# A change to a kernel

A Trainium2 kernel in raw Bass. Each change is traced through the code before it is run; then its result is given, and at the end why.

## The inputs

From the reference program:

~~~python
D_MODEL = 1024
BATCH = 1
SEQ = 1024
DEPTH = 2
DEC_BATCH = 8
DEC_SEQ = 8
PAST_LEN = 256
PAGE_SIZE = 128
N_A_LAYERS = DEPTH // 2
N_B_LAYERS = DEPTH - N_A_LAYERS
D_FF = 4 * D_MODEL
EPS = 1e-6
A_HEADS = 8
A_DK = D_MODEL // A_HEADS
A_DV = D_MODEL // A_HEADS
A_QK_W = A_HEADS * A_DK
A_V_W = A_HEADS * A_DV
A_CONV = 4
A_CHUNK = 64
A_CONV_W = 2 * A_QK_W + A_V_W
A_IN_W = A_CONV_W + A_V_W + 2 * A_HEADS
B_HEADS = 8
B_HD = D_MODEL // (2 * B_HEADS)
B_QK_W = B_HEADS * 2 * B_HD
B_V_W = B_HEADS * 2 * B_HD
ROPE_THETA = 500000.0
ROT_DIM = B_HD // 4
Q_BLOCK = 128
kernel_name = "yoco_gdn_diffattn_step"
~~~

## The kernel

This version passes the check below. Parts that the changes do not touch are left out, as marked.

~~~python
import math
import numpy as np
import concourse.bass as bass
from concourse import mybir
F32 = mybir.dt.float32
F32R = mybir.dt.float32r
BF16 = mybir.dt.bfloat16
I32 = mybir.dt.int32
ALU = mybir.AluOpType
ACT = mybir.ActivationFunctionType
AX = mybir.AxisListType
ds = bass.ds
P = 128
D = 1024
KC = D // P
SEQ = 1024
NB, NQ = 8, 8
NS = NB * NQ
T = SEQ + NS
GRP = 364
TP = 3 * GRP
WIDTH = [GRP, GRP, T - 2 * GRP]
H = 8
# ... lines 24 to 26 left out
TAPS = 4
CONVW = 3 * D
U = SEQ // P + 1
UW = U * P
NG = 3
GW = 3 * P
LV = 7
HB = P // 2
B_HD = 64
# ... lines 36 to 41 left out
NEG = -1e30
def causal_mask():
    j, i = np.arange(P)[:, None], np.arange(P)[None, :]
    prompt = (i >= j).astype(np.float32)
    sample = ((i >= j) & (i // NQ == j // NQ)).astype(np.float32)
    return np.stack([prompt, prompt, prompt, sample], 1)
def level_masks():
    j, i = (np.arange(P) % HB)[:, None], np.arange(HB)[None, :]
    out = []
    for l in range(LV - 1):
        b = 1 << l
        out.append(-((i // (2 * b) == j // (2 * b)) & (i % (2 * b) >= b) & (j % (2 * b) < b)).astype(np.float32))
    out.append((i == j).astype(np.float32))
    return np.stack(out, 1)
# ... lines 56 to 67 left out
        self.sem, self.per = nc.alloc_semaphore(name), per
    def at(self, i, k=None):
        v = i * self.per + (self.per if k is None else k)
        return max(v, 0) if isinstance(v, int) else v
class Slab:
    def __init__(self, n0, per=0, j=0):
        self.args = (n0, per, j)
        self.slot = n0 % 2
        self.n = n0 + per * j
        self.half = n0 // 2 + (per // 2) * j
# ... lines 78 to 80 left out
def program(nc, x_prompt, x_sample, cache_k, cache_v, page_table, state_delta, state_conv,
# ... lines 82 to 87 left out
    class Region:
        def __init__(self, at):
            self.at = at
        def tensor(self, name, shape, dt=F32):
            size = int(np.prod(shape[1:])) * (2 if dt == BF16 else 4)
            t = nc.alloc_sbuf_tensor_at(name, shape, dt, offset=base + self.at)
            self.at += (size + 31) // 32 * 32
            assert self.at <= top, (name, self.at, top)
            return t
    mem = Region(0)
# ... lines 98 to 101 left out
    RAW = [mem.tensor(f"w_raw{s}", [P, KC, P]) for s in range(2)]
# ... lines 103 to 105 left out
    IDENT = mem.tensor("ident", [P, P])
    ONES = mem.tensor("ones", [P, P])
    PAR = mem.tensor("params", [P, 44])
    cw_at = mem.at
    CW = mem.tensor("conv_w", [P, TAPS, 3, H])
    LAM = mem.tensor("lam", [P, 2])
# ... lines 112 to 115 left out
    PS = nc.alloc_psum_tensor("ps", [P, 8, 512], F32)
# ... lines 117 to 121 left out
    def load_slab(sp, s, src, wide=False):
        dst = RAW[s.slot][:, :, :]
        if wide:
            dst = dst.rearrange("p (k a) c -> p k (a c)", a=2)
        sp.wait_ge(w_lo.sem, w_lo.at(s.n - 2))
        sp.dma_start(dst, src).then_inc(w_dma[s.slot], 16)
# ... lines 128 to 134 left out
    def hi_slab(act, s):
        act.wait_ge(w_scaled.sem, w_scaled.at(s.n))
        act.wait_ge(w_used.sem, w_used.at(s.n - 2))
        nc.scalar.activation(WH[s.slot][:, :, :], RAW[s.slot][:, :, :], ACT.Copy).then_inc(w_hi.sem, 1)
    def lo_slab(dve, s):
        dve.wait_ge(w_hi.sem, w_hi.at(s.n))
        nc.vector.tensor_tensor(WL[s.slot][:, :, :], RAW[s.slot][:, :, :], WH[s.slot][:, :, :].bitcast(F32),
                                ALU.subtract).then_inc(w_lo.sem, 1)
# ... lines 143 to 156 left out
    block_stack = block_cm.__enter__()
    mem = Region(work_at)
# ... lines 159 to 165 stand in the diff
    SSC = mem.tensor("sum_sq_token", [P, U])
    DIAG = [mem.tensor(f"diag{i}", [P, P]) for i in range(2)]
    SQ0 = mem.tensor("sq_token", [P, D])
    keep = Region(top - 12288)
    INC = keep.tensor("inc", [P, 4, P])
    LMASK = keep.tensor("level_masks", [P, LV, HB])
    BM = keep.tensor("batch_mask", [NS, NB])
    SCT = keep.tensor("state_conv_t", [P, 3, H, NB, TAPS - 1])
    HSA = keep.tensor("head_scalars_all", [P, H, 6, U])
    HS = keep.tensor("head_scalars", [P, 6, U])
    E8A = keep.tensor("sample_decay_all", [P, H, NB])
    E8 = keep.tensor("sample_decay", [P, NB])
    CWH = keep.tensor("conv_w_head", [P, TAPS, 3])
    TAIL = keep.tensor("conv_tail", [P, 3, 27])
    TAILT = keep.tensor("conv_tail_t", [27, 3, P])
    c_in = nc.alloc_semaphore("constants_in")
    r_in = nc.alloc_semaphore("rows_in")
    x_in = [nc.alloc_semaphore(f"x_in{i}") for i in range(4)]
    s_tr = Steps(nc, "start_transposed")
    s_cp = Steps(nc, "start_copied")
    t_tr = Steps(nc, "xy_transposed")
    t_hi = Steps(nc, "x_hi_and_y_copied_by_scalar")
    t_lo = Steps(nc, "x_lo_and_y_copied_by_vector")
    t_ss = Steps(nc, "x_sum_sq")
    t_dg = Steps(nc, "x_diag")
    t_bc = Steps(nc, "x_sum_bcast")
    l_dv = Steps(nc, "lam_vector")
# ... lines 193 to 236 stand in the diff
                mm = nc.tensor.transpose(PS[:, b + k // 4, (k % 4) * P:(k % 4) * P + w],
                                         XIN[t % 4][0:w, k * P:(k + 1) * P], IDENT[0:w, 0:w])
# ... lines 239 to 257 stand in the diff
        nc.tensor.matmul(PS[:, t // 4, (t % 4) * P:(t % 4) * P + w], ONES[0:w, :], DIAG[t % 2][0:w, 0:w],
                         start=True, stop=True).then_inc(t_bc.sem, 1)
    def exp_ln_set():
        nc.scalar.preload_act_table_set("natural_log_exp_and_others")
    def start_scalar(act):
# ... lines 263 to 269 stand in the diff
            nc.scalar.activation(SQ0[0:w, :], XIN[t % 4][0:w, :], ACT.Square,
                                 accum_out=SSC[0:w, t:t + 1]).then_inc(t_ss.sem, 1)
            act.wait_ge(t_tr.sem, t_tr.at(t))
            b = 4 + 2 * (t % 2)
            for half in range(2):
# ... lines 275 to 299 stand in the diff
            dve.wait_ge(t_bc.sem, t_bc.at(t - 2))
            nc.vector.tensor_scalar(DIAG[t % 2][0:w, 0:w], IDENT[0:w, 0:w], SSC[0:w, t:t + 1], None,
                                    ALU.mult).then_inc(t_dg.sem, 1)
            dve.wait_ge(t_hi.sem, t_hi.at(t))
            b = 4 + 2 * (t % 2)
            for half in range(2):
                c = (slice(None), slice(4 * half, 4 * half + 4), slice(t * P, t * P + w))
# ... lines 307 to 313 stand in the diff
        dve.wait_ge(l_ac.sem, l_ac.at(0))
        nc.vector.tensor_tensor(LSC[:, 6:7], LSC[:, 3:4], LSC[:, 2:3], ALU.subtract).then_inc(l_dv.sem, 1)
# ... lines 316 to 321 stand in the diff
    QKV = [mem.tensor(f"{n}_t", [P, UW]) for n in "qkv"]
    ZS = mem.tensor("z_silu", [P, TP])
    QD = mem.tensor("q_decayed", [P, UW])
    a_lt = mem.at
    LT = mem.tensor("lower_t", [P, U, HB])
    LX = mem.tensor("lower_cross_t", [HB, U, HB])
    a_at = mem.at
# ... lines 329 to 332 left out
    UI = mem.tensor("inverse_t", [P, U, P])
    a_y = mem.at
    YY = mem.tensor("half_product", [P, U, HB])
    mem.at = a_y + UW * 4
    ATT = mem.tensor("attn_t", [P, U, P])
    a_k = mem.at
    KB = mem.tensor("k_scaled", [P, U, P])
    KD = mem.tensor("k_decayed", [P, U, P])
# ... lines 341 to 346 left out
    assert mem.at <= top - 12288, (mem.at, top - 12288)
    SB8 = Region(a_lt).tensor("state_sample", [P, NB, P])
    SQ = Region(a_at).tensor("squares", [P, TP])
    WT = Region(a_t).tensor("w_t", [P, U, P])
    DT = Region(a_u).tensor("decay_t", [P, UW])
# ... lines 352 to 358 stand in the diff
    BAF = mem.tensor("ba_features", [P, TP])
    BA = mem.tensor("ba", [P, U, 16])
    GT = [mem.tensor(f"gate{i}", [P, H, U]) for i in range(4)]
    ADT = mem.tensor("a_log_dt", [P, 2, H])
# ... lines 363 to 427 stand in the diff
        act.wait_ge(g_act.sem, g_act.at(2))
        nc.scalar.activation(GT[2][:, :, :], GT[2][:, :, :], ACT.Exp, scale=-1.0).then_inc(g_act.sem, 1)
# ... lines 430 to 436 stand in the diff
        nc.scalar.activation(HSA[:, :, 5, :], PS[:, 6, 0:U * H].rearrange("p (u h) -> p h u", h=H),
# ... lines 438 to 463 stand in the diff
        dve.wait_ge(g_act.sem, g_act.at(5))
        step(nc.vector.tensor_scalar(GT[0][:, :, :], GT[0][:, :, :], 1.0, None, ALU.add))
        step(nc.vector.reciprocal(HSA[:, :, 1, :], GT[0][:, :, :]))
        step(nc.vector.scalar_tensor_tensor(GT[2][:, :, :], GT[1][:, :, :], 0.0, GT[2][:, :, :], ALU.max, ALU.add))
        step(nc.vector.tensor_tensor(GT[2][:, :, :], GT[2][:, :, :],
                                     ADT[:, 0, :].unsqueeze(2).to_broadcast([P, H, U]), ALU.mult))
        step(nc.vector.tensor_scalar(HSA[:, :, 0, :], GT[2][:, :, :], -1.0, None, ALU.mult))
        nc.vector.memset(HSA[NS:P, :, 0, U - 1:U], 0.0)
# ... lines 472 to 490 stand in the diff
    a_cv = Steps(nc, "conv_taps", TAPS)
# ... lines 492 to 553 left out
    TI, UC = TU[:, 0], TU[:, 1]
# ... lines 555 to 557 left out
    def load_in(sp, g, s):
        load_slab(sp, in_slab(g, s), w_in_a[0, :, ds(s * D + g * P, P)].rearrange("(k p) c -> p k c", p=P))
# ... lines 560 to 564 left out
    def next_head_loads(sp, g):
        if isinstance(g, int) and g == H - 1:
            proj_a.first_loads(sp)
        else:
# ... lines 569 to 575 stand in the diff
        tails_out(sp, 0)
    def delta_sync(sp, h, g):
        if g is not None:
            load_in(sp, g, 2)
# ... lines 580 to 583 left out
        if g is not None:
            load_in(sp, g, 3)
# ... lines 586 to 673 left out
    def delta_levels_tensor(pe, h):
        def half(r):
            L, G = r // 3 + 1, r % 3
# ... lines 677 to 695 left out
        def join(r):
            L, G = r // 3 + 1, r % 3
# ... lines 698 to 758 left out
    def scan_sample_u(pe, h):
        pe.wait_ge(d_uc.sem, d_uc.at(h, U - 1))
        pe.wait_ge(d_si, 16 * h + 16)
        last = U - 1
# ... lines 763 to 766 left out
        mm = nc.tensor.matmul(PS[:, 3, 0:NS], VB[:, last, :], UI[:, last, 0:NS], start=False, stop=True,
                              skip_group_check=True)
        mm.then_inc(d_pu.sem, 1)
    def scan_sample_o(pe, h):
        last = U - 1
        pe.wait_ge(d_uc.sem, d_uc.at(h, U))
        pe.wait_ge(d_oc.sem, d_oc.at(h, U - 1))
        nc.tensor.transpose(PS[:, 4, 0:P], U8T[:, :], IDENT[:, :]).then_inc(d_pu.sem, 1)
# ... lines 775 to 779 left out
        mm = nc.tensor.matmul(PS[:, 3, 0:NS], U8[:, :], ATT[0:NS, last, 0:NS], start=False, stop=True,
                              skip_group_check=True)
        mm.then_inc(d_po.sem, 1)
    def scan_sample_state(pe, h):
        last = U - 1
# ... lines 785 to 790 left out
    def first_products(pe, n):
        for b in range(3):
            pe.wait_ge(a_ev.sem, a_ev.at(n.n, b + 1) - 4)
            for t, (w, x) in enumerate(((WH, XH), (WH, XL), (WL, XH))):
                nc.tensor.matmul(PS[:, b, 0:GRP], w[n.slot][:, 0, :], x[:, 0, b * GRP:(b + 1) * GRP],
                                 start=t == 0, stop=False)
    def delta_first_window_tensor(pe):
        for s in range(4):
            n = in_slab(0, s)
            pe.wait_ge(w_lo.sem, w_lo.at(n.n))
# ... lines 801 to 806 stand in the diff
                    tail_tensor(pe, 0)
# ... lines 808 to 881 left out
    def delta_main_scalar(act, h, slab):
        act.wait_ge(d_pu.sem, d_pu.at(h, 0))
        for G in range(NG):
            act.wait_ge(d_df.sem, d_df.at(h, G + 1))
            for x in range(3):
                u = 3 * G + x
                ins = nc.scalar.activation(DB[:, cols(u)], DT[:, cols(u)], ACT.Exp, bias=HS[:, 0, u:u + 1])
# ... lines 889 to 895 left out
        for G in range(NG):
# ... lines 897 to 901 left out
            for x in range(3):
                u = 3 * G + x
                ins = nc.scalar.activation(KD[:, u, :], PS[:, G, cols(x)], ACT.Copy, scale=HS[:, 4, u:u + 1])
            ins.then_inc(d_vk.sem, 1)
        for r in range(NR):
            L, G = r // 3 + 1, r % 3
# ... lines 908 to 915 left out
            rows = slice(0, P) if L < LV - 1 else half_rows(1)
            nc.scalar.activation(gc(YY, G, n)[rows], PS[rows, G, 0:n * HB], ACT.Copy).then_inc(d_yc.sem, 1)
            if L == LV - 1:
                for v in range(2):
                    q = half_rows(v)
                    ins = nc.scalar.activation(g3(UI, G)[q, :, hcols(v)], UC[q, 3 * G:3 * G + 3, :], ACT.Copy)
                ins.then_inc(d_dc.sem, 1)
        for G in range(NG):
            act.wait_ge(d_pw.sem, d_pw.at(h, G + 1))
            act.wait_ge(d_py.sem, d_py.at(h))
            nc.scalar.activation(g3(WT, G), b3(G), ACT.Copy, scale=-1.0).then_inc(d_wc.sem, 1)
    def u_scalar(act, h, t):
# ... lines 928 to 932 left out
        nc.scalar.activation(UU[t % 2][:, :], PS[:, 3, 0:P], ACT.Copy, scale=HS[:, 1, t:t + 1]).then_inc(d_uc.sem, 1)
    def sample_u_t_scalar(act, h):
        act.wait_ge(d_pu.sem, d_pu.at(h, U))
        nc.scalar.activation(U8T[:, :], PS[:, 3, 0:P], ACT.Copy).then_inc(d_uc.sem, 1)
    def sample_u_scalar(act, h):
        act.wait_ge(d_pu.sem, d_pu.at(h))
        nc.scalar.activation(U8[:, :], PS[0:NS, 4, 0:P], ACT.Copy, scale=HS[0:NS, 1, U - 1:U]).then_inc(d_uc.sem, 1)
    def o_scalar(act, h, t):
# ... lines 941 to 943 left out
        w = tile_width(t)
# ... lines 945 to 951 stand in the diff
                exp_ln_set()
            elif s == 2:
                act.wait_ge(a_si.sem, a_si.at(0, 1))
                norm_square(act, q_sq, QKV[0][:, 0:TP])
# ... lines 956 to 1030 left out
    def delta_main_vector(dve, h, slab):
        dve.wait_ge(d_pu.sem, d_pu.at(h, 0))
        def differences(G):
            dve.wait_ge(d_pg.sem, d_pg.at(h, G + 1))
            for x in range(3):
                u = 3 * G + x
                ins = nc.vector.tensor_scalar(DT[:, cols(u)], PS[:, G, cols(x)], HS[:, 2, u:u + 1], 0.0,
# ... lines 1038 to 1065 left out
        for r in range(NR):
            L, G = r // 3 + 1, r % 3
# ... lines 1068 to 1112 left out
    def conv_tap(dve, h, g, s, w):
        i = 3 * g + s
        if w == 0:
            dve.wait_ge(a_ev.sem, a_ev.at(4 * g + s))
            if s == 0 and h is not None:
                dve.wait_ge(d_kk.sem, d_kk.at(h))
                dve.wait_ge(d_tk.sem, d_tk.at(h))
        else:
            dve.wait_ge(a_cv.sem, a_cv.at(i, w))
        for out, src in ((QKV[s][:, 0:SEQ], RP[s % 2][:, w:w + SEQ]),
                         (QKV[s][:, SEQ:T].rearrange("p (b q) -> p b q", b=NB), RS[s % 2][:, :, w:w + NQ])):
            if w == 0:
                ins = nc.vector.tensor_scalar(out, src, CWH[:, w, s:s + 1], None, ALU.mult)
            else:
                ins = nc.vector.scalar_tensor_tensor(out, src, CWH[:, w, s:s + 1], out, ALU.mult, ALU.add)
        ins.then_inc(a_cv.sem, 1)
    def evacuate(dve, g, s):
        n = in_slab(g, s).n
        if s == 3:
            dve.wait_ge(o_mu.sem, o_mu.at(g - 1, 1))
            dve.wait_ge(w_used.sem, w_used.at(n))
            for b in range(3):
                c = slice(b * GRP, (b + 1) * GRP)
                nc.vector.tensor_tensor(ZS[:, c], PS[:, b, 0:GRP], RSTD[:, c], ALU.mult).then_inc(a_ev.sem, 1 + b // 2)
            return
        p, q = RP[s % 2], RS[s % 2]
        o = TAPS - 1
        if s == 2:
            dve.wait_ge(a_cv.sem, a_cv.at(3 * g))
        else:
            dve.wait_ge(a_cv.sem, a_cv.at(3 * g - 1))
        nc.vector.tensor_copy(q[:, :, 0:o], SCT[:, s, ds(g, 1), :, :].rearrange("p a b w -> p (a b) w"))
        dve.wait_ge(w_used.sem, w_used.at(n))
        for b in range(2):
            nc.vector.tensor_tensor(p[:, o + b * GRP:o + (b + 1) * GRP], PS[:, b, 0:GRP], RSTD[:, b * GRP:(b + 1) * GRP],
                                    ALU.mult).then_inc(a_ev.sem, 1)
        r = SEQ - 2 * GRP
        nc.vector.tensor_tensor(p[:, o + 2 * GRP:o + SEQ], PS[:, 2, 0:r], RSTD[:, 2 * GRP:SEQ], ALU.mult)
        nc.vector.tensor_tensor(q[:, :, o:o + NQ], PS[:, 2, r:r + NS].rearrange("p (b q) -> p b q", b=NB),
                                RSTD[:, SEQ:T].rearrange("p (b q) -> p b q", b=NB), ALU.mult).then_inc(a_ev.sem, 1)
        dve.wait_ge(a_ev.sem, a_ev.at(n, 3))
        nc.vector.tensor_copy(TAIL[:, s, 0:o], p[:, SEQ:SEQ + o])
        nc.vector.tensor_copy(TAIL[:, s, o:o + NB * o].rearrange("p (b w) -> p b w", b=NB),
                              q[:, :, NQ:NQ + o]).then_inc(a_ev.sem, 1)
    def evacuate_q(dve, g, b):
# ... lines 1158 to 1172 left out
        nc.vector.tensor_tensor(q[:, :, o:o + NQ], PS[:, bank, r:r + NS].rearrange("p (b q) -> p b q", b=NB),
                                RSTD[:, SEQ:T].rearrange("p (b q) -> p b q", b=NB), ALU.mult).then_inc(a_ev.sem, 1)
# ... lines 1175 to 1177 left out
        nc.vector.tensor_copy(TAIL[:, 0, o:o + NB * o].rearrange("p (b w) -> p b w", b=NB),
                              q[:, :, NQ:NQ + o]).then_inc(a_ev.sem, 1)
    def qk_normed(dve, g, s):
        dve.wait_ge(q_ln.sem, q_ln.at(2 * g + s))
        src = QKV[s][:, 0:TP]
        nc.vector.scalar_tensor_tensor(src, src, DH ** -0.5 if s == 0 else 1.0, RN[:, :], ALU.mult,
                                       ALU.mult).then_inc(q_mu.sem, 1)
    def conv_weights(dve, g):
        dve.wait_ge(a_cv.sem, a_cv.at(3 * g - 1))
        nc.vector.tensor_copy(CWH[:, :, :], CW[:, :, :, ds(g, 1)].rearrange("p w s a -> p w (s a)")).then_inc(a_cw.sem, 1)
        dve.wait_ge(a_cw.sem, a_cw.at(g))
    def head_scalars(dve, g):
        nc.vector.tensor_scalar(E8[:, :], E8A[:, ds(g, 1), :].rearrange("p a b -> p (a b)"), 1.0, None, ALU.mult)
# ... lines 1191 to 1205 stand in the diff
                head_scalars(dve, 0)
            evacuate(dve, 0, s)
        qk_normed(dve, 0, 1)
    def gate_o(dve, h, step):
        o = MIX[:, ds(h, 1), :].rearrange("p a c -> p (a c)")
        if step == 0:
# ... lines 1212 to 1253 left out
    def delta_main_gpsimd(pool, h):
        pool.wait_ge(d_pu.sem, d_pu.at(h, 0))
        for L in range(LV - 1):
            for G in range(NG):
# ... lines 1258 to 1269 left out
                if L == 3:
                    m = 0 if G < 2 else 1
                    nc.gpsimd.tensor_tensor(g3(ATT, G), g3(ATT, G), INC[:, m:m + 3, :], ALU.mult).then_inc(d_am.sem, 1)
                nc.gpsimd.tensor_tensor(AT[:, L % 3, 3 * G:3 * G + n, :], g3(LT, G, n),
                                        LMASK[:, L:L + 1, :].to_broadcast([P, n, HB]), ALU.mult).then_inc(d_at.sem, 1)
# ... lines 1275 to 1284 left out
    def delta_window_gpsimd(pool, h, g):
# ... lines 1286 to 1291 left out
        nc.gpsimd.tensor_tensor(UZ[:, :, :], U8[:, :].unsqueeze(1).to_broadcast([NS, NB, P]),
                                BM[:, :].unsqueeze(2).to_broadcast([NS, NB, P]), ALU.mult).then_inc(d_uz.sem, 1)
        pool.wait_ge(d_po.sem, d_po.at(h))
        pool.wait_ge(d_si, 16 * h + 16)
        nc.gpsimd.tensor_tensor(SB8[:, :, :], SB8[:, :, :], bc(E8[:, :]), ALU.mult).then_inc(d_uz.sem, 1)
    def over_delta_heads(eng, body):
# ... lines 1298 to 1304 stand in the diff
        over_delta_heads(sp, body)
# ... lines 1306 to 1311 stand in the diff
            delta_levels_tensor(pe, h)
            delta_window_tensor(pe, h, h + 1)
# ... lines 1314 to 1317 left out
    def delta_all_scalar(act):
        hi_slab(act, Slab(0))
# ... lines 1320 to 1324 left out
        over_delta_heads(act, body)
        delta_main_scalar(act, H - 1, None)
# ... lines 1327 to 1332 stand in the diff
            dve.wait_ge(q_mu.sem, q_mu.at(2 * h + 1))
            delta_main_vector(dve, h, in_slab(h + 1, 1))
            delta_window_vector(dve, h, h + 1)
        over_delta_heads(dve, body)
# ... lines 1337 to 1345 stand in the diff
            scale_slab(pool, in_slab(h + 1, 1), G_MIX0)
            delta_main_gpsimd(pool, h)
# ... lines 1348 to 1351 left out
    mem = Region(mix_at)
    OL = mem.tensor("mix_lo", [P, H, TP], F32R)
    mem = Region(mix_at)
    HID0 = [mem.tensor(f"hidden0_{n}", [P, 4, TP], F32R) for n in ("hi", "lo")]
    mem = Region(work_at)
# ... lines 1357 to 1362 left out
    mem = Region(work_at)
# ... lines 1364 to 1393 left out
        def tensor(self, pe):
            def body(j):
                for s in range(2):
                    n = self.slab(j, s)
                    pe.wait_ge(w_lo.sem, w_lo.at(n.n))
                    pe.wait_ge(self.free.sem, self.free.at(2 * j + s - 2))
                    for k in range(KC):
                        if j == 0 and s == 0:
                            pe.wait_ge(self.lo.sem, self.lo.at(k))
                        mm = slab_products(n, 3 * s, OH, OL, [k], KC)
                    mm.then_inc(w_used.sem, 1)
            for j in range(KC // 2):
                body(j)
# ... lines 1407 to 1513 left out
        def tensor(self, pe):
            def body(part, kind, g, par, s, n, o, op, u, up, d, after):
                first = part == "head" and s == 0
                pe.wait_ge(w_lo.sem, w_lo.at(n.n))
                if kind == "up":
                    pe.wait_ge(self.free.sem, self.free.at(o - 2))
                    for k in range(KC):
                        if first:
                            self.before.x_ready(pe, k)
                        mm = slab_products(n, 3 * op, XH, XL, [k], KC)
                    mm.then_inc(w_used.sem, 1)
                    if first:
                        pe.wait_ge(self.before.sums.sem, self.before.sums.at(KC - 1))
                        for c in range(3):
                            if c == 2:
                                pe.wait_ge(self.rs.sem, self.rs.at(0, 1))
                            nc.tensor.matmul(PS[:, 6 + c % 2, 0:WIDTH[c]], ONES[:, :], SQA[:, c * GRP:c * GRP + WIDTH[c]],
                                             start=True, stop=True).then_inc(self.ss.sem, 1)
                    return
                if s == 0:
                    pe.wait_ge(self.lo.sem, self.lo.at(4 * g + 3))
                for a in range(2):
                    pe.wait_ge(self.free.sem, self.free.at(o + a - 2))
                    mm = slab_products(n, 3 * ((op + a) % 2), HID[par][0], HID[par][1], range(4), 4,
                                       cols=slice(a * P, (a + 1) * P))
                    mm.then_inc(self.half.sem if a == 0 else w_used.sem, 1)
            self.run(pe, body)
# ... lines 1541 to 1627 left out
    mem = Region(work_at)
# ... lines 1629 to 1633 left out
    KS = [KS0, KS1]
# ... lines 1635 to 1642 left out
    PT = [mem.tensor(f"probs_t{i}", [P, SEQ // P, P]) for i in range(2)]
# ... lines 1644 to 1663 left out
    VR = MIX[:, H - 1, :]
# ... lines 1665 to 1711 left out
    def att_load(sp, j, a, s):
        src = w_q_b[0] if s == 1 else w_kv
# ... lines 1714 to 1726 left out
    def att_sync(sp):
# ... lines 1728 to 1733 left out
        for n, full in enumerate((np.eye(P), np.where(k > q, NEG, 0.0))):
            for part in range(2):
                rows = full[part * B_HD:(part + 1) * B_HD]
# ... lines 1737 to 1739 left out
        for dst, a, name in ((COS[:, :], tables[:, 0], "c_cos"), (SIN[:, :], tables[:, 1], "c_sin"),
                             (BO64[:, :], np.kron(np.eye(2), np.ones((B_HD, B_HD))), "c_map_ones"),
                             (STK[:, :], np.concatenate([np.eye(NS)] * 2), "c_stack"),
                             (MASKF[:, :], mask, "c_masks")):
# ... lines 1744 to 1748 left out
        def key_pages(h, before=None):
            head = ds(h, 1)
            for n in range(NB * NPG):
                src = cache_k[pages[n], :, head, :, :].rearrange("a t b m d -> (a t b) (m d)")
# ... lines 1753 to 1768 left out
        def body(j, a):
            h = 2 * j + a
            last = is_head(j, a, H - 1)
# ... lines 1772 to 1774 left out
            for n in range(NB * NPG):
                src = cache_v[pages[n], :, head, :].rearrange("a t b d -> (a t b) d")
# ... lines 1777 to 1879 left out
        mm = nc.tensor.matmul(PS[:, 6, SUMS:SUMS + w], ONES[:, :], SQO[p % 2][:, 0:w], start=True, stop=i == NT)
# ... lines 1881 to 2307 left out
        for step in range(3):
# ... lines 2309 to 2312 left out
        for step in range(3):
# ... lines 2314 to 2538 left out
~~~

## The check

Each version is built for the chip and then run in the instruction-level simulator with its race detector on. The run must end, and the outputs must be finite and agree with the reference within bounds. A version can fail by a data race, a semaphore race, a deadlock, NaN or inf, wrong values, a read of memory that it has not written, or a refusal by the build. The simulator fills memory that was never written with NaN and refuses most reads of bytes that still belong to an earlier tile.

## Change 1, to the kernel above

~~~diff
--- before.py
+++ after.py
@@ -159,7 +159,7 @@
     XIN = [mem.tensor(f"x_in{i}", [P, D]) for i in range(4)]
     PROWS = mem.tensor("param_rows", [44, P])
     CROWS = mem.tensor("conv_rows", [TAPS * 3 * H, P])
-    SROWS = mem.tensor("state_conv_rows", [NB * (TAPS - 1), CONVW])
+    SROWS = mem.tensor("state_conv_rows", [4 * NB * (TAPS - 1), CONVW // 4])
     LROW = mem.tensor("lam_row", [1, 2, 2, B_HD])
     LPROD = mem.tensor("lam_prod", [1, 2, B_HD])
     LSC = mem.tensor("lam_scalars", [1, 8])
@@ -193,44 +193,62 @@
     l_ac = Steps(nc, "lam_scalar")
     n_ln = Steps(nc, "rstd_steps")
     pads = Steps(nc, "pads_set")
-    N_CONST, N_ROWS = 5, 17
+    N_CONST, N_ROWS = 13, 9
     def tile_width(t):
         return P if t < SEQ // P else NS
+    def x_rows_in(sp, t):
+        if t >= 4:
+            sp.wait_ge(t_tr.sem, t_tr.at(t - 4))
+            sp.wait_ge(t_ss.sem, t_ss.at(t - 4))
+        w = tile_width(t)
+        src = x_prompt[0, t * P:(t + 1) * P, :] if t < U - 1 else x_sample.rearrange("b q d -> (b q) d")
+        sp.dma_start(XIN[t % 4][0:w, :], src).then_inc(x_in[t % 4], 16)
+    def x_in_at(t):
+        return 16 * (t // 4 + 1) + (16 if t % 4 == 0 else 0)
     def start_sync(sp):
-        def const(dst, a, name):
-            sp.dma_start(dst, nc.inline_tensor(np.ascontiguousarray(a), name).ap()).then_inc(c_in, 16)
-        const(IDENT[:, :], np.eye(P, dtype=np.float32), "c_ident")
-        xs = x_sample.rearrange("b q d -> (b q) d")
-        for t in range(U):
-            if t == 4:
-                const(ONES[:, :], np.ones((P, P), np.float32), "c_ones")
-                rows = [(0, ln_mix[0]), (8, ln_mix[1]), (16, ln_mlp[0]), (24, ln_mlp[1]), (32, ln_kv)]
-                for r, v in rows:
-                    sp.dma_start(PROWS[r:r + KC, :], v.rearrange("(k c) -> k c", c=P)).then_inc(r_in, 16)
-                sp.dma_start(PROWS[40:41, :], o_norm_a).then_inc(r_in, 16)
-                sp.dma_start(PROWS[41:42, :], subln_b).then_inc(r_in, 16)
-                for m in range(2):
-                    c = slice(m * B_HD, (m + 1) * B_HD)
-                    sp.dma_start(PROWS[42:43, c], k_norm.rearrange("(a c) -> a c", a=1)).then_inc(r_in, 16)
-                    sp.dma_start(PROWS[43:44, c], q_norm_b).then_inc(r_in, 16)
-                sp.dma_start(CROWS[:, :], conv_a[0].rearrange("w (r c) -> (w r) c", c=P)).then_inc(r_in, 16)
-                sp.dma_start(SROWS[:, :], state_conv[0].rearrange("b w c -> (b w) c")).then_inc(r_in, 16)
-                for n, v in enumerate((lam_q1, lam_k1, lam_q2, lam_k2)):
-                    sp.dma_start(LROW[:, n // 2, n % 2, :], v).then_inc(r_in, 16)
-                const(INC[:, :, :], causal_mask(), "c_inc")
-                const(LMASK[:, :, :], level_masks(), "c_levels")
-                const(BM[:, :], np.repeat(np.eye(NB, dtype=np.float32), NQ, 0), "c_batch")
-            if t >= 4:
-                sp.wait_ge(t_tr.sem, t_tr.at(t - 4))
-                sp.wait_ge(t_ss.sem, t_ss.at(t - 4))
-            w = tile_width(t)
-            src = x_prompt[0, t * P:(t + 1) * P, :] if t < U - 1 else xs
-            sp.dma_start(XIN[t % 4][0:w, :], src).then_inc(x_in[t % 4], 16)
+        def inline(dst, a, name):
+            return sp.dma_start(dst, nc.inline_tensor(np.ascontiguousarray(a.astype(np.float32)), name).ap())
+        inline(IDENT[:, :], np.eye(P), "c_ident").then_inc(x_in[0], 16)
+        x_rows_in(sp, 0)
+        x_rows_in(sp, 1)
+        for r, v in ((0, ln_mix), (16, ln_mlp)):
+            sp.dma_start(PROWS[r:r + 16, :], v.rearrange("l (k c) -> (l k) c", c=P)).then_inc(r_in, 16)
+        sp.dma_start(PROWS[32:40, :], ln_kv.rearrange("(k c) -> k c", c=P)).then_inc(r_in, 16)
+        sp.dma_start(PROWS[40:41, :], o_norm_a).then_inc(r_in, 16)
+        sp.dma_start(PROWS[41:42, :], subln_b).then_inc(r_in, 16)
+        for m in range(2):
+            c = slice(m * B_HD, (m + 1) * B_HD)
+            sp.dma_start(PROWS[42:43, c], k_norm.rearrange("(a c) -> a c", a=1)).then_inc(r_in, 16)
+            sp.dma_start(PROWS[43:44, c], q_norm_b).then_inc(r_in, 16)
+        x_rows_in(sp, 2)
+        x_rows_in(sp, 3)
+        end = 4 * D + 2 * H
+        sp.dma_start(WBR[:, :, :], w_in_a[0, :, end - P:end].rearrange("(k p) c -> p k c", p=P)).then_inc(gp, 16)
+        x_rows_in(sp, 4)
+        load_in(sp, 0, 0)
+        x_rows_in(sp, 5)
+        sp.dma_start(CROWS[:, :], conv_a[0].rearrange("w (r c) -> (w r) c", c=P)).then_inc(c_in, 16)
+        sp.dma_start(SROWS[:, :].rearrange("(q r) c -> q r c", q=4),
+                     state_conv[0].rearrange("b w c -> (b w) c").rearrange("r (q c) -> q r c", q=4)).then_inc(c_in, 16)
+        sp.dma_start(ADT[:, 0, :], a_log[0, :].partition_broadcast(P)).then_inc(c_in, 16)
+        sp.dma_start(ADT[:, 1, :], dt_bias[0, :].partition_broadcast(P)).then_inc(c_in, 16)
+        x_rows_in(sp, 6)
+        for n, v in enumerate((lam_q1, lam_k1, lam_q2, lam_k2)):
+            sp.dma_start(LROW[:, n // 2, n % 2, :], v).then_inc(c_in, 16)
+        x_rows_in(sp, 7)
+        x_rows_in(sp, 8)
+        load_in(sp, 0, 1)
+        inline(INC[:, :, :], causal_mask(), "c_inc").then_inc(c_in, 16)
+        inline(LMASK[:, :, :], level_masks(), "c_levels").then_inc(c_in, 16)
+        inline(BM[:, :], np.repeat(np.eye(NB), NQ, 0), "c_batch").then_inc(c_in, 16)
+        inline(BO8[:, :], np.kron(np.eye(P // NQ), np.ones((NQ, NQ))), "c_batch_ones").then_inc(c_in, 16)
+        bm = np.zeros((P, NB))
+        bm[:NS] = np.repeat(np.eye(NB), NQ, 0)
+        inline(BMF[:, :], bm, "c_batch_mask").then_inc(c_in, 16)
     def start_tensor(pe):
-        pe.wait_ge(c_in, 16 * N_CONST)
         for t in range(U):
             w = tile_width(t)
-            pe.wait_ge(x_in[t % 4], 16 * (t // 4 + 1))
+            pe.wait_ge(x_in[t % 4], x_in_at(t))
             pe.wait_ge(t_lo.sem, t_lo.at(t - 2))
             b = 4 + 2 * (t % 2)
             for k in range(KC):
@@ -239,19 +257,20 @@
             mm.then_inc(t_tr.sem, 1)
             if t >= 1:
                 sum_bcast(pe, t - 1)
+            if t == 3:
+                pe.wait_ge(r_in, 16 * N_ROWS)
+                nc.tensor.transpose(PS[:, 3, 0:44], PROWS[:, :], IDENT[0:44, 0:44]).then_inc(s_tr.sem, 1)
         sum_bcast(pe, U - 1)
-        pe.wait_ge(r_in, 16 * N_ROWS)
-        nc.tensor.transpose(PS[:, 3, 0:44], PROWS[:, :], IDENT[0:44, 0:44]).then_inc(s_tr.sem, 1)
+    def start_rows_tensor(pe):
+        pe.wait_ge(c_in, 16 * N_CONST)
         pe.wait_ge(s_cp.sem, s_cp.at(0))
-        nc.tensor.transpose(PS[:, 3, 0:96], CROWS[:, :], IDENT[0:96, 0:96]).then_inc(s_tr.sem, 1)
+        nc.tensor.transpose(PS[:, 3, 0:96], CROWS[:, :], IDENT[0:96, 0:96])
+        for c in range(6):
+            dst = PS[:, 3, (c + 1) * 96:(c + 2) * 96] if c < 2 else PS[:, 7, (c - 2) * 96:(c - 1) * 96]
+            mm = nc.tensor.transpose(dst, SROWS[:, c * P:(c + 1) * P], IDENT[0:96, 0:96])
+        mm.then_inc(s_tr.sem, 1)
         pe.wait_ge(l_dv.sem, l_dv.at(4))
-        pe.wait_ge(s_cp.sem, s_cp.at(1))
-        nc.tensor.matmul(PS[:, 3, 0:2], ONES[0:1, :], LSC[:, 4:6], start=True, stop=True).then_inc(s_tr.sem, 1)
-        pe.wait_ge(t_lo.sem, t_lo.at(U - 1))
-        for r in range(24):
-            mm = nc.tensor.transpose(PS[:, 4 + r // 12, (r % 12) * 24:(r % 12) * 24 + 24],
-                                     SROWS[:, r * P:(r + 1) * P], IDENT[0:24, 0:24])
-        mm.then_inc(s_tr.sem, 1)
+        nc.tensor.matmul(PS[:, 7, 384:386], ONES[0:1, :], LSC[:, 4:6], start=True, stop=True).then_inc(s_tr.sem, 1)
     def sum_bcast(pe, t):
         pe.wait_ge(t_dg.sem, t_dg.at(t))
         w = tile_width(t)
@@ -263,7 +282,7 @@
         exp_ln_set()
         for t in range(U):
             w = tile_width(t)
-            act.wait_ge(x_in[t % 4], 16 * (t // 4 + 1))
+            act.wait_ge(x_in[t % 4], x_in_at(t))
             if t == 0:
                 act.wait_ge(pads.sem, pads.at(0))
             act.wait_ge(t_ss.sem, t_ss.at(t - 1))
@@ -275,25 +294,33 @@
                 ins = nc.scalar.activation(XH[:, 4 * half:4 * half + 4, t * P:t * P + w],
                                            PS[:, b + half, :].rearrange("p (k c) -> p k c", k=4)[:, :, 0:w], ACT.Copy)
             ins.then_inc(t_hi.sem, 1)
-        act.wait_ge(s_tr.sem, s_tr.at(0))
-        nc.scalar.activation(PAR[:, :], PS[:, 3, 0:44], ACT.Copy).then_inc(s_cp.sem, 1)
-        act.wait_ge(s_tr.sem, s_tr.at(1))
-        nc.scalar.activation(CW[:, :, :, :].rearrange("p a b c -> p (a b c)"), PS[:, 3, 0:96], ACT.Copy).then_inc(s_cp.sem, 1)
+            if t == 3:
+                act.wait_ge(s_tr.sem, s_tr.at(0))
+                nc.scalar.activation(PAR[:, :], PS[:, 3, 0:44], ACT.Copy).then_inc(s_cp.sem, 1)
+            elif t == 6:
+                act.wait_ge(g_pool.sem, g_pool.at(0))
+                nc.scalar.activation(WBH[:, :, :], WBR[:, :, :], ACT.Copy).then_inc(g_act.sem, 1)
+    def start_rows_scalar(act):
         act.wait_ge(l_dv.sem, l_dv.at(1))
         nc.scalar.activation(LSC[:, 2:4], LSC[:, 0:2], ACT.Exp).then_inc(l_ac.sem, 1)
+        hi_slab(act, Slab(1))
+        act.wait_ge(s_tr.sem, s_tr.at(1))
+        nc.scalar.activation(CW[:, :, :, :].rearrange("p a b c -> p (a b c)"), PS[:, 3, 0:96], ACT.Copy)
+        tails = SCT[:, :, :, :, :].rearrange("p s h b w -> p (s h) (b w)").rearrange("p (q c) r -> p c q r", q=4)
+        for c in range(6):
+            rows = PS[:, 3, (c + 1) * 96:(c + 2) * 96] if c < 2 else PS[:, 7, (c - 2) * 96:(c - 1) * 96]
+            ins = nc.scalar.activation(tails[:, c], rows.rearrange("p (q r) -> p q r", q=4), ACT.Copy)
+        ins.then_inc(s_cp.sem, 1)
         act.wait_ge(s_tr.sem, s_tr.at(2))
-        nc.scalar.activation(LAM[:, :], PS[:, 3, 0:2], ACT.Copy).then_inc(s_cp.sem, 1)
-        act.wait_ge(s_tr.sem, s_tr.at(3))
-        nc.scalar.activation(SCT[:, :, :, :, :].rearrange("p s h b w -> p (s h b w)").rearrange("p (k c) -> p k c", k=2),
-                             PS[:, 4:6, 0:288], ACT.Copy).then_inc(s_cp.sem, 1)
+        nc.scalar.activation(LAM[:, :], PS[:, 7, 384:386], ACT.Copy).then_inc(s_cp.sem, 1)
     def start_vector(dve):
         nc.vector.memset(XH[:, :, T:TP].bitcast(F32), 0.0)
         nc.vector.memset(XL[:, :, T:TP].bitcast(F32), 0.0)
         nc.vector.memset(MIX[:, :, T:TP], 0.0)
         nc.vector.memset(RSTD[:, T:TP], 0.0)
         nc.vector.memset(PS[:, 2:4, WIDTH[2]:GRP], 0.0)
+        nc.vector.memset(ONES[:, :], 1.0)
         nc.vector.memset(SSC[:, :], 0.0).then_inc(pads.sem, 1)
-        dve.wait_ge(c_in, 16 * N_CONST)
         for t in range(U):
             w = tile_width(t)
             dve.wait_ge(t_ss.sem, t_ss.at(t))
@@ -307,7 +334,10 @@
                 ins = nc.vector.tensor_tensor(XL[c], PS[:, b + half, :].rearrange("p (k c) -> p k c", k=4)[:, :, 0:w],
                                               XH[c].bitcast(F32), ALU.subtract)
             ins.then_inc(t_lo.sem, 1)
-        dve.wait_ge(r_in, 16 * N_ROWS)
+            if t == 6:
+                gates_split_vector(dve)
+    def start_rows_vector(dve):
+        dve.wait_ge(c_in, 16 * N_CONST)
         nc.vector.tensor_tensor(LPROD[:, :, :], LROW[:, :, 0, :], LROW[:, :, 1, :], ALU.mult).then_inc(l_dv.sem, 1)
         dve.wait_ge(l_dv.sem, l_dv.at(0))
         nc.vector.tensor_reduce(LSC[:, 0:2], LPROD[:, :, :], AX.X, ALU.add).then_inc(l_dv.sem, 1)
@@ -316,6 +346,7 @@
         dve.wait_ge(l_dv.sem, l_dv.at(2))
         for c, sign in ((4, 1.0), (5, -1.0)):
             nc.vector.tensor_scalar(LSC[:, c:c + 1], LSC[:, 6:7], -LAM_INIT, sign, ALU.add, ALU.mult).then_inc(l_dv.sem, 1)
+        lo_slab(dve, Slab(1))
     mem = Region(work_at)
     RP = [mem.tensor(f"conv_in_prompt{i}", [P, TAPS - 1 + SEQ]) for i in range(2)]
     RS = [mem.tensor(f"conv_in_sample{i}", [P, NB, TAPS - 1 + NQ]) for i in range(2)]
@@ -352,7 +383,7 @@
     DB = Region(a_y).tensor("decay_beta_t", [P, UW])
     UZ = Region(a_y).tensor("u_by_batch", [NS, NB, P])
     RN = Region(a_k).tensor("head_rstd", [P, TP])
-    mem = Region(a_lt)
+    mem = Region(a_at + 4384)
     WBR = mem.tensor("w_ba_raw", [P, KC, P])
     WBH = mem.tensor("w_ba_hi", [P, KC, P], F32R)
     WBL = mem.tensor("w_ba_lo", [P, KC, P], F32R)
@@ -363,65 +394,55 @@
     GZ = mem.tensor("g_by_batch", [P, H, NB])
     BO8 = mem.tensor("batch_ones", [P, P])
     BMF = mem.tensor("batch_mask_full", [P, NB])
+    assert mem.at <= a_k
     gp = nc.alloc_semaphore("gate_in")
     g_pool = Steps(nc, "gate_pool")
     g_pe = Steps(nc, "gate_pe")
     g_act = Steps(nc, "gate_scalar")
     g_dve = Steps(nc, "gate_vector")
     g_bf = Steps(nc, "gate_features")
-    def gates_sync(sp):
-        sp.wait_ge(t_dg.sem, t_dg.at(U - 1))
-        sp.wait_ge(s_cp.sem, s_cp.at(3))
-        end = 4 * D + 2 * H
-        sp.dma_start(WBR[:, :, :], w_in_a[0, :, end - P:end].rearrange("(k p) c -> p k c", p=P)).then_inc(gp, 16)
-        sp.dma_start(ADT[:, 0, :], a_log[0, :].partition_broadcast(P)).then_inc(gp, 16)
-        sp.dma_start(ADT[:, 1, :], dt_bias[0, :].partition_broadcast(P)).then_inc(gp, 16)
-        bo = np.kron(np.eye(P // NQ), np.ones((NQ, NQ))).astype(np.float32)
-        sp.dma_start(BO8[:, :], nc.inline_tensor(bo, "c_batch_ones").ap()).then_inc(gp, 16)
-        bm = np.zeros((P, NB), np.float32)
-        bm[:NS] = np.repeat(np.eye(NB, dtype=np.float32), NQ, 0)
-        sp.dma_start(BMF[:, :], nc.inline_tensor(bm, "c_batch_mask").ap()).then_inc(gp, 16)
     def gates_gpsimd(pool):
         pool.wait_ge(s_cp.sem, s_cp.at(0))
-        pool.wait_ge(gp, 80)
+        pool.wait_ge(gp, 16)
         nc.gpsimd.tensor_tensor(WBR[:, :, :], WBR[:, :, :],
                                 gain(G_MIX0).unsqueeze(2).to_broadcast([P, KC, P]), ALU.mult).then_inc(g_pool.sem, 1)
     def gates_tensor(pe):
         pe.wait_ge(g_dve.sem, g_dve.at(0))
         pe.wait_ge(t_lo.sem, t_lo.at(U - 1))
-        pe.wait_ge(s_cp.sem, s_cp.at(3))
         for k in range(KC):
             for t, (w, x) in enumerate(((WBH, XH), (WBH, XL), (WBL, XH))):
                 for g in range(3):
                     mm = nc.tensor.matmul(PS[:, 4 + g, 0:WIDTH[g]], w[:, k, :], x[:, k, g * GRP:g * GRP + WIDTH[g]],
                                           start=(k == 0 and t == 0), stop=(k == KC - 1 and t == 2))
         mm.then_inc(g_pe.sem, 1)
+    def gates_to_token_tensor(pe):
         pe.wait_ge(g_bf.sem, g_bf.at(0))
-        pe.wait_ge(n_ln.sem, n_ln.at(1))
         for u in range(U):
             w = tile_width(u)
-            mm = nc.tensor.transpose(PS[0:w, u // 3, (u % 3) * P:(u % 3 + 1) * P], BAF[:, u * P:u * P + w],
+            mm = nc.tensor.transpose(PS[0:w, 4 + u // 3, (u % 3) * P:(u % 3 + 1) * P], BAF[:, u * P:u * P + w],
                                      IDENT[:, :])
         mm.then_inc(g_pe.sem, 1)
+    def gates_sums_tensor(pe):
         pe.wait_ge(g_dve.sem, g_dve.at(10))
-        for u in range(U):
-            nc.tensor.matmul(PS[:, 5, u * H:(u + 1) * H], INC[:, 0 if u < U - 1 else 3, :], HSA[:, :, 0, u],
-                             start=True, stop=True)
-        for u in range(U):
-            nc.tensor.matmul(PS[:, 6, u * H:(u + 1) * H], ONES[:, :] if u < U - 1 else BO8[:, :], HSA[:, :, 0, u],
-                             start=True, stop=True)
+        prompt = HSA[:, :, 0, 0:U - 1].rearrange("p h u -> p u h")
+        sample = HSA[:, :, 0, U - 1]
+        last = slice((U - 1) * H, U * H)
+        nc.tensor.matmul(PS[:, 5, 0:(U - 1) * H], INC[:, 0, :], prompt, start=True, stop=True)
+        nc.tensor.matmul(PS[:, 5, last], INC[:, 3, :], sample, start=True, stop=True)
+        nc.tensor.matmul(PS[:, 6, 0:(U - 1) * H], ONES[:, :], prompt, start=True, stop=True)
+        nc.tensor.matmul(PS[:, 6, last], BO8[:, :], sample, start=True, stop=True)
         pe.wait_ge(g_dve.sem, g_dve.at(11))
+        pe.wait_ge(s_cp.sem, s_cp.at(2))
         nc.tensor.matmul(PS[:, 7, 0:H * NB], ONES[:, :], GZ[:, :, :].rearrange("p h b -> p (h b)"),
                          start=True, stop=True).then_inc(g_pe.sem, 1)
     def gates_scalar(act):
-        act.wait_ge(g_pool.sem, g_pool.at(0))
-        nc.scalar.activation(WBH[:, :, :], WBR[:, :, :], ACT.Copy).then_inc(g_act.sem, 1)
         act.wait_ge(t_bc.sem, t_bc.at(U - 1))
         nc.scalar.activation(RSTD[:, 0:SEQ].rearrange("p (a c) -> p a c", a=2), PS[:, 0:2, :], ACT.Ln,
                              scale=1.0 / D, bias=EPS).then_inc(n_ln.sem, 1)
         nc.scalar.activation(RSTD[:, SEQ:T], PS[:, 2, 0:NS], ACT.Ln, scale=1.0 / D, bias=EPS).then_inc(n_ln.sem, 1)
         act.wait_ge(n_ln.sem, n_ln.at(1))
         nc.scalar.activation(RSTD[:, 0:T], RSTD[:, 0:T], ACT.Exp, scale=-0.5).then_inc(n_ln.sem, 1)
+        start_rows_scalar(act)
         act.wait_ge(g_dve.sem, g_dve.at(4))
         nc.scalar.activation(GT[0][:, :, :], GT[0][:, :, :], ACT.Exp, scale=-1.0).then_inc(g_act.sem, 1)
         nc.scalar.activation(GT[2][:, :, :], GT[1][:, :, :], ACT.Abs).then_inc(g_act.sem, 1)
@@ -430,7 +451,7 @@
         act.wait_ge(g_act.sem, g_act.at(3))
         nc.scalar.activation(GT[2][:, :, :], GT[2][:, :, :], ACT.Ln, bias=1.0).then_inc(g_act.sem, 1)
         nc.scalar.activation(ADT[:, 0, :], ADT[:, 0, :], ACT.Exp).then_inc(g_act.sem, 1)
-        act.wait_ge(g_dve.sem, g_dve.at(13))
+        act.wait_ge(g_dve.sem, g_dve.at(14))
         nc.scalar.activation(HSA[:, :, 0, :], GT[0][:, :, :], ACT.Ln).then_inc(g_act.sem, 1)
         nc.scalar.activation(HSA[:, :, 3, :], HSA[:, :, 2, :], ACT.Exp).then_inc(g_act.sem, 1)
         nc.scalar.activation(HSA[:, :, 4, :], GT[3][:, :, :], ACT.Exp).then_inc(g_act.sem, 1)
@@ -438,26 +459,27 @@
                              ACT.Exp).then_inc(g_act.sem, 1)
         nc.scalar.activation(E8A[:, :, :], PS[:, 7, 0:H * NB].rearrange("p (h b) -> p h b", b=NB),
                              ACT.Exp).then_inc(g_act.sem, 1)
+    def gate_step(dve, i, ins):
+        ins.then_inc(g_dve.sem, 1)
+        dve.wait_ge(g_dve.sem, g_dve.at(i))
+    def gates_split_vector(dve):
+        dve.wait_ge(g_act.sem, g_act.at(0))
+        gate_step(dve, 0, nc.vector.tensor_tensor(WBL[:, :, :], WBR[:, :, :], WBH[:, :, :].bitcast(F32), ALU.subtract))
+        gate_step(dve, 1, nc.vector.memset(BA[:, :, :], 0.0))
     def gates_vector(dve):
-        n = [0]
+        n = [2]
         def step(ins):
-            ins.then_inc(g_dve.sem, 1)
+            gate_step(dve, n[0], ins)
             n[0] += 1
-            dve.wait_ge(g_dve.sem, g_dve.at(n[0] - 1))
-        dve.wait_ge(s_cp.sem, s_cp.at(3))
-        dve.wait_ge(g_act.sem, g_act.at(0))
-        step(nc.vector.tensor_tensor(WBL[:, :, :], WBR[:, :, :], WBH[:, :, :].bitcast(F32), ALU.subtract))
-        step(nc.vector.memset(BA[:, :, :], 0.0))
         dve.wait_ge(n_ln.sem, n_ln.at(2))
         dve.wait_ge(g_pe.sem, g_pe.at(0))
-        dve.wait_ge(gp, 80)
         nc.vector.tensor_tensor(grouped(BAF[:, :]), banks(4), grouped(RSTD[:, :]), ALU.mult).then_inc(g_bf.sem, 1)
         dve.wait_ge(g_pe.sem, g_pe.at(1))
         for g in range(3):
             m = 3 if g < 2 else 2
             nc.vector.tensor_copy(BA[:, 3 * g:3 * g + m, :],
-                                  PS[:, g, 0:m * P].rearrange("p (u c) -> p u c", u=m)[:, :, P - 2 * H:P])
-        step(nc.vector.tensor_copy(BA[0:NS, U - 1, :], PS[0:NS, 2, 3 * P - 2 * H:3 * P]))
+                                  PS[:, 4 + g, 0:m * P].rearrange("p (u c) -> p u c", u=m)[:, :, P - 2 * H:P])
+        step(nc.vector.tensor_copy(BA[0:NS, U - 1, :], PS[0:NS, 6, 3 * P - 2 * H:3 * P]))
         step(nc.vector.tensor_copy(GT[0][:, :, :], BA[:, :, 0:H].rearrange("p u h -> p h u")))
         step(nc.vector.tensor_tensor(GT[1][:, :, :], BA[:, :, H:2 * H].rearrange("p u h -> p h u"),
                                      ADT[:, 1, :].unsqueeze(2).to_broadcast([P, H, U]), ALU.add))
@@ -472,19 +494,25 @@
         step(nc.vector.memset(HSA[NS:P, :, 1, U - 1:U], 0.0))
         step(nc.vector.tensor_tensor(GZ[:, :, :], HSA[:, :, 0, U - 1:U].to_broadcast([P, H, NB]),
                                      BMF[:, :].unsqueeze(1).to_broadcast([P, H, NB]), ALU.mult))
+        for i in range(2):
+            nc.vector.memset(RP[i][:, 0:TAPS - 1], 0.0)
+        for i in range(3):
+            nc.vector.memset(QKV[i][:, T:UW], 0.0)
+        step(nc.vector.memset(QD[:, T:UW], 0.0))
+        assert n[0] == 13, n[0]
+    def gates_sums_vector(dve):
+        n = [13]
+        def step(ins):
+            gate_step(dve, n[0], ins)
+            n[0] += 1
         dve.wait_ge(g_pe.sem, g_pe.at(2))
         step(nc.vector.tensor_copy(HSA[:, :, 2, :], PS[:, 5, 0:U * H].rearrange("p (u h) -> p h u", h=H)))
         step(nc.vector.tensor_tensor(GT[3][:, :, :], PS[:, 6, 0:U * H].rearrange("p (u h) -> p h u", h=H),
                                      HSA[:, :, 2, :], ALU.subtract))
         dve.wait_ge(g_act.sem, g_act.at(10))
         step(nc.vector.tensor_scalar(HSA[:, :, 0, :], HSA[:, :, 0, :], -1.0, None, ALU.mult))
-        nc.vector.memset(HSA[NS:P, :, 0, U - 1:U], NEG)
-        for i in range(2):
-            nc.vector.memset(RP[i][:, 0:TAPS - 1], 0.0)
-        for i in range(3):
-            nc.vector.memset(QKV[i][:, T:UW], 0.0)
-        step(nc.vector.memset(QD[:, T:UW], 0.0))
-        assert n[0] == 16, n[0]
+        step(nc.vector.memset(HSA[NS:P, :, 0, U - 1:U], NEG))
+        assert n[0] == 17, n[0]
     a_ev = Steps(nc, "conv_in_ready", 4)
     a_un = Steps(nc, "next_q_unit_products", 2)
     a_cw = Steps(nc, "conv_w_ready")
@@ -569,7 +597,7 @@
             load_in(sp, g + 1, 0)
             load_in(sp, g + 1, 1)
     def delta_first_sync(sp):
-        for s in range(4):
+        for s in range(2, 4):
             load_in(sp, 0, s)
         next_head_loads(sp, 0)
         sp.wait_ge(a_tc.sem, a_tc.at(0))
@@ -801,6 +829,10 @@
             if s == 0:
                 pe.wait_ge(n_ln.sem, n_ln.at(1))
             for k in range(KC):
+                if s == 0 and k == 3:
+                    gates_to_token_tensor(pe)
+                if s == 1 and k == 1:
+                    gates_sums_tensor(pe)
                 if s == 2 and 2 <= k < 5:
                     pe_norm(pe, q_pe, q_sq, q_ln, 0, k - 2)
                 if s == 3 and k == 4:
@@ -945,7 +977,7 @@
         nc.scalar.activation(OR[:, t * P:t * P + w],
                              PS[:, 4 if t < U - 1 else 3, 0:w], ACT.Copy).then_inc(d_oc.sem, 1)
     def delta_first_window_scalar(act):
-        for s in range(4):
+        for s in range(1, 4):
             hi_slab(act, Slab(s + 1))
             if s == 1:
                 silu(act, 0, 0)
@@ -1191,15 +1223,16 @@
         nc.vector.tensor_scalar(HS[:, :, :], HSA[:, ds(g, 1), :, :].rearrange("p a s u -> p (a s) u"), 1.0,
                                 None, ALU.mult).then_inc(d_hs.sem, 1)
     def delta_first_window_vector(dve):
+        dve.wait_ge(s_cp.sem, s_cp.at(1))
         conv_weights(dve, 0)
-        for s in range(4):
-            if s > 0:
-                conv_tap(dve, None, 0, s - 1, 0)
-                conv_tap(dve, None, 0, s - 1, 1)
+        evacuate(dve, 0, 0)
+        gates_sums_vector(dve)
+        for s in range(1, 4):
+            conv_tap(dve, None, 0, s - 1, 0)
+            conv_tap(dve, None, 0, s - 1, 1)
             lo_slab(dve, Slab(s + 1))
-            if s > 0:
-                conv_tap(dve, None, 0, s - 1, 2)
-                conv_tap(dve, None, 0, s - 1, 3)
+            conv_tap(dve, None, 0, s - 1, 2)
+            conv_tap(dve, None, 0, s - 1, 3)
             if s == 2:
                 qk_normed(dve, 0, 0)
             if s == 3:
@@ -1298,7 +1331,6 @@
         for h in range(H - 1):
             body(h)
     def delta_all_sync(sp):
-        gates_sync(sp)
         delta_first_sync(sp)
         def body(h):
             delta_sync(sp, h, h + 1)
@@ -1306,6 +1338,7 @@
         delta_sync(sp, H - 1, None)
     def delta_all_tensor(pe):
         gates_tensor(pe)
+        start_rows_tensor(pe)
         delta_first_window_tensor(pe)
         def body(h):
             delta_pre_tensor(pe, h)
@@ -1327,6 +1360,7 @@
         delta_window_scalar(act, H - 1, None)
     def delta_all_vector(dve):
         lo_slab(dve, Slab(0))
+        start_rows_vector(dve)
         gates_vector(dve)
         delta_first_window_vector(dve)
         def body(h):
@@ -1337,9 +1371,8 @@
         delta_main_vector(dve, H - 1, None)
         delta_window_vector(dve, H - 1, None)
     def delta_all_gpsimd(pool):
-        pool.wait_ge(s_cp.sem, s_cp.at(0))
+        gates_gpsimd(pool)
         scale_slab(pool, Slab(0), G_MIX0)
-        gates_gpsimd(pool)
         for s in range(4):
             scale_slab(pool, Slab(s + 1), G_MIX0)
         def body(h):
~~~

### Trace

1. Hunks in order:
- SROWS becomes [96, 768].
- start_sync is reordered, with IDENT on x_in[0], N_CONST 13 and N_ROWS 9.
- PROWS is transposed at t == 3. CROWS, SROWS and LAM move to start_rows_*, in banks 3 and 7.
- DVE sets ONES.
- WBR's region moves to a_at + 4384.
- gates_sync goes. The token transposes move to banks 4-6 inside slab 0, and the sums go inside slab 1.
- g_dve is renumbered. Slabs 0 and 1 load early. The first-window loops of SP, ACT and DVE start at 1 or 2.

2. DMA counts. c_in gets CROWS 1, SROWS 1, ADT 2, LROW 4, INC, LMASK, BM, BO8 and BMF 5, which makes 13. r_in gets 2 + 1 + 1 + 1 + 4 = 9. x_in[0] gets IDENT plus tiles 0, 4 and 8; `x_in_at` gives 32, 48, 64, and 16, 16, 16 for t = 1, 2, 3. Tile 4 is issued only after t_tr(0) and t_ss(0), so 32 has been reached by then. The full totals of c_in and r_in are awaited, so no partial count can be mistaken.

3. Who sees IDENT and ONES, now that the c_in waits are gone? PE and ACT wait x_in[0] >= 32 at t = 0. DVE waits t_ss(0), raised by ACT after that wait. ONES is a DVE memset before pads; sum_bcast waits t_dg, a later DVE increment. Both are ordered.

4. Bytes from work_at. Start: XIN 16384, PROWS to 16896, CROWS to 17408, SROWS (3072) to 20480, LROW to 21504, LPROD to 22016, LSC to 22048, SSC to 22112, DIAG to 23136, SQ0 to 27232. Delta: RP to 8256, RS to 8960, QKV to 22784, ZS to 27168, QD to 31776 = a_lt, LT and LX to 36384 = a_at. WBR starts at 40768, above both 27232 and SQ (36384 to 40768). The early WBR, ADT, BO8 and BMF loads therefore hit no start buffer. The gate area is 19264 bytes, ending at 60032; a_k depends on left-out lines, and the new assert guards it. RN sits at a_k, beyond it.

5. Do the pad memsets in gates_vector strike live start data? QKV[1][:, T:UW] is 17920 to 18176, inside SROWS; QKV[2]'s pad is 22528 to 22784, inside DIAG; RP pads lie in XIN. DVE has waited g_pe(1), raised in gates_to_token_tensor, which PE runs after start_rows_tensor. The Trainium skill (TensorE) states that matmuls complete in program order, so the SROWS, CROWS, DIAG and LSC reads on PE are finished. ACT's reads of XIN and writes of SQ0 precede t_hi, which DVE has also seen.

6. PSUM bank 3. The DVE pad memset (cols 360:364) precedes t_lo(1), which PE awaits at t = 3 before writing cols 0:44. ACT copies after s_tr(0); PE writes bank 3 again only after s_cp(0). CROWS and two SROWS blocks take cols 0:288; four blocks take bank 7 cols 0:384, and LAM 384:386. Tile 7 was the last reader of bank 7, and gates_tensor waited t_lo(8). GZ's matmul into bank 7 waits s_cp(2), after the LAM copy.

7. Banks 4-6. DVE reads them into BAF, then g_bf(0), then PE transposes into 4 + u//3. DVE copies BA (g_dve 2), and the sums wait g_dve(10). No overlap remains. Bank 6 cols 360:364 still hold tile 7's finite values, multiplied by RSTD's zero pad.

8. g_dve numbering. Split gives 0, 1. gates_vector: BA 2, GT0 3, GT1 4, add 5, reciprocal 6, max 7, mult 8, HSA 9, memset 10, GZ 11, QD 12, so n = 13. Sums: 13, 14, then 15, 16, giving 17. ACT's wait on 14 covers GT[3] and bank 6. g_act runs 0 to 10 as awaited.

9. Deadlock? At t = 6 ACT raises t_hi(6), then waits g_pool(0); pool needs s_cp(0) (ACT, t = 3) and gp (before tile 4's wait). DVE raises t_lo(6) before waiting g_act(0). Then ACT hi_slab(0), RSTD, and start_rows_scalar waits l_dv(1), which follows lo_slab(0) on DVE. l_ac(0) comes before hi_slab(1), so DVE reaches l_dv(4) and lo_slab(1). PE raises s_tr(1), s_tr(2), then slab 0 to k = 3 with g_bf; DVE needs n_ln(2) and g_pe(0). g_pe(1) lets gates_vector finish with ACT's g_act(5). evacuate(0,0) needs w_used(0), reached with no wait on DVE's later code. In slab 1, w_lo(1) is already raised, so g_pe(2) arrives; ACT and DVE finish the sums and slab 2 proceeds. No cycle in the printed lines; lines 1320-1324 are left out.

10. Layout of SROWS. Row q*24 + r holds channels q*768 onward; block c transposed gives column q*24 + r and channel q*768 + c*128 + p. `tails[:, c]` targets s*h index q*6 + c with r = b*3 + w. The mapping agrees. PROWS rows 0:16 and 16:32 keep the order of the first four of the old five loads.

11. The SROWS load itself: `SROWS[:, :].rearrange("(q r) c -> q r c", q=4)` has dims of steps 24 rows, 1 row, 1 element. Dim 1 steps whole partitions on the SBUF side. The Trainium skill (DMA) warns that such a pattern builds and runs on the chip, but the later step is applied inside the partition, so data misses its rows. If the simulator models that, rows are left unwritten and PE reads NaN or foreign bytes. If it takes the pattern flat, every row is filled. The skill does not say which the simulator does. This suspicion remains open.

12. Remaining readers. SCT and CW are read by DVE after s_cp(1); ADT readers are behind c_in directly or through l_dv(1). HSA slot 0 is overwritten by ACT only after g_dve(14), which follows g_pe(2). The first-window slabs load 0, 1 early, then 2, 3, each once, and hi/lo run once per slab. The prompt rhs `p h u -> p u h` matches the (u h) columns of banks 5 and 6.

13. Counts, orderings, addresses and values close. The riskiest new access is SROWS's partition-split DMA, whose filling is ordered by `pe.wait_ge(c_in, 16 * N_CONST)` but whose addressing depends on step 11; an unwritten read would be the failure there. The aliasing memset of QKV[1] over SROWS is closed by g_pe(1). The forecast is a pass, with step 11 as the main doubt.

Verdict before the run: it passes the check (chance of passing: 71 in 100).

### Result

The version was refused by the build.

~~~text
AssertionError: Cannot rearrange SBTensorHandle or PSumTensorHandle across different partitions
  line 2569, in kernel: program(nc, *args)
  line 2496, in program: @block_stack.sync
  line 2498, in _: start_sync(sp)
  line 231, in start_sync: sp.dma_start(SROWS[:, :].rearrange("(q r) c -> q r c", q=4),
~~~

## Trying a fix

Step 11 singled out this very access. The message's line 231 is the SROWS load in `start_sync`; the assertion rejects its SBUF view `"(q r) c -> q r c"`, which splits the 96 partitions of SROWS. The build refuses it, so the simulator's reading never matters. Four loads of 24 rows each keep the layout.

~~~diff
--- before.py
+++ after.py
@@ -194,5 +194,5 @@
     n_ln = Steps(nc, "rstd_steps")
     pads = Steps(nc, "pads_set")
-    N_CONST, N_ROWS = 13, 9
+    N_CONST, N_ROWS = 16, 9
     def tile_width(t):
         return P if t < SEQ // P else NS
@@ -229,6 +229,8 @@
         x_rows_in(sp, 5)
         sp.dma_start(CROWS[:, :], conv_a[0].rearrange("w (r c) -> (w r) c", c=P)).then_inc(c_in, 16)
-        sp.dma_start(SROWS[:, :].rearrange("(q r) c -> q r c", q=4),
-                     state_conv[0].rearrange("b w c -> (b w) c").rearrange("r (q c) -> q r c", q=4)).then_inc(c_in, 16)
+        nr, nch = NB * (TAPS - 1), CONVW // 4
+        for q in range(4):
+            sp.dma_start(SROWS[q * nr:(q + 1) * nr, :],
+                         state_conv[0, :, :, q * nch:(q + 1) * nch].rearrange("b w c -> (b w) c")).then_inc(c_in, 16)
         sp.dma_start(ADT[:, 0, :], a_log[0, :].partition_broadcast(P)).then_inc(c_in, 16)
         sp.dma_start(ADT[:, 1, :], dt_bias[0, :].partition_broadcast(P)).then_inc(c_in, 16)
~~~

Each load now takes a plain partition slice of 24 rows and 768 matching source channels, so no SBUF view splits partitions. c_in gains three increments, 13 to 16, and both waits use `N_CONST`. The row order that `tails` expects is unchanged. The region assert ran before line 231 and held. The main risk is a second refusal, for instance the three-dimensional `prompt` operand in `gates_sums_tensor`, or a race that was never reached. Chance of passing: 77 in 100.

The patched version failed with a data race.

~~~text
PsumBankConflict: PSUM bank conflict (core 0): Activation READ(ps) and the earlier PE WRITE(ps) both use PSUM bank 7, partitions 0-31, and nothing orders them: the earlier instruction is PE instruction #162 and engine Activation is only synchronized with PE instructions through #161. Two engines may not access one 2048-byte PSUM bank within the same 32-partition quadrant at the same time, reads included and whether or not their bytes overlap (here partitions 0-127 on PE and 0-127 on Activation): the bank is one single-ported RAM per partition and the hardware does not arbitrate. On trn2 the NEFF runs to completion and NRT reports TRAINIUM_NC_ERROR_TYPE_PSUM_COLLISION (NRT_EXEC_COMPLETED_WITH_ERR, code 1004), a colliding read can return corrupted data and a colliding Activation or DVE write is mostly dropped; measured for every pairing of a PE write, an Activation read or write and a DVE read or write in one block, clean across quadrants and across banks. Order the two with a semaphore wait, or put them on different banks. (neuron-cc's scheduler fences such pairs, in a pass concourse 
~~~

### A second try, on top of the first

The first try's cause was right: the build now accepts the SROWS loads, and a fault that the refusal hid shows. The Activation READ and the earlier PE WRITE meet in bank 7, partitions 0-31; Activation is ordered only after PE #161, not #162. The numbers fit the LAM matmul as #162 and the last SROWS transpose, which raises s_tr(1), as #161. After s_tr(1), ACT copies bank 7 columns 0:384, while PE waits only l_dv(4), not this copy, and writes columns 384:386. Disjoint columns do not help within one bank and quadrant. The change moved LAM to bank 7 and dropped its `s_cp.at(1)` wait. That wait must return: ACT raises s_cp(1) after all six tail copies. Another bank would need fresh checking. The message's end is cut.

~~~diff
--- before.py
+++ after.py
@@ -273,4 +273,5 @@
         mm.then_inc(s_tr.sem, 1)
         pe.wait_ge(l_dv.sem, l_dv.at(4))
+        pe.wait_ge(s_cp.sem, s_cp.at(1))
         nc.tensor.matmul(PS[:, 7, 384:386], ONES[0:1, :], LSC[:, 4:6], start=True, stop=True).then_inc(s_tr.sem, 1)
     def sum_bcast(pe, t):
~~~

PE now writes LAM only after ACT's reads of bank 7, and ACT reads LAM after s_tr(2). No cycle arises: s_cp(1) needs s_tr(1), raised earlier on PE, and `hi_slab(act, Slab(1))`, which rests on the early load and Pool's scaling. The GZ matmul already waits s_cp(2). No count changes. The remaining risk is another bank or byte conflict deeper in the first window, where the gate work now overlaps slabs 0 and 1 and some lines are left out. Chance of passing: 77 in 100.

The patched version passed the check.

The pass confirms both patches together: the partition-slice loads build, and the restored `pe.wait_ge(s_cp.sem, s_cp.at(1))` orders the LAM matmul after ACT's tail copies. The run of the first patch stopped at bank 7, so it says nothing of the SROWS values; the run of the second compared the outputs with the reference. The patched version was not run on a chip. The order added is what the fault needs. It also holds the PE work that follows in program order, `delta_first_window_tensor` included, until ACT has made those copies.

## Why change 1 failed

The rule of the refusal is the message's: an SBUF or PSUM handle may not be rearranged across partitions. The DRAM source may be split. Before the change SROWS was loaded whole, as 24 rows of CONVW columns.

The second rule is the Trainium skill's (PSUM): two engines stay apart by bank and quadrant, not by columns. Before the change, LAM's matmul waited for ACT's copy out of bank 3.

On a chip. The build refuses this version, so no program exists and nothing reaches a chip.

The trace in hindsight. Step 11 reached the right line, took "builds and runs" as settled and asked only how the simulator addresses the pattern. The builder refuses the rearrange before any pattern exists. The printed code hinted at it: its other on-chip rearranges leave the partition axis alone.

Step 6 stopped at disjoint columns of bank 7, and step 13 was wrong that the orderings close. Neither asked whether ACT still reads the bank when PE goes on to LAM. The run after the first patch showed this second fault; the patched version passed with the wait.

To carry over. When a change reshapes a DMA's on-chip side, check that the rearrange leaves the partition axis whole; this builder refuses a split of it, so the blocking must use partition slices or the DRAM side. When it moves PSUM work to a shared bank, check the order by bank and quadrant, not by columns.
